# A change to a kernel

A Trainium2 kernel in raw Bass. Each change is traced through the code before it is run; then its result is given, and at the end why.

## The inputs

From the reference program:

~~~python
D_MODEL = 1024
BATCH = 1
SEQ = 256
DEPTH = 2
MEM_LEN = 256
RNN_WIDTH = D_MODEL
RNN_BLOCKS = 4
RNN_BLOCK = RNN_WIDTH // RNN_BLOCKS
CONV_WIDTH = 4
LRU_C = 8.0
HEAD_DIM = 64
N_Q_HEADS = D_MODEL // HEAD_DIM
N_KV_HEADS = 2
GROUP = N_Q_HEADS // N_KV_HEADS
ATTN_WIDTH = N_Q_HEADS * HEAD_DIM
KV_WIDTH = N_KV_HEADS * HEAD_DIM
WINDOW = 128
BLOCK = 128
ROPE_THETA = 500000.0
ROT_DIM = HEAD_DIM // 4
IN_COLS = 2 * RNN_WIDTH + ATTN_WIDTH + 2 * KV_WIDTH + 2 * D_MODEL
CROSS_HEADS = 4
CROSS_HEAD_DIM = D_MODEL // CROSS_HEADS
CROSS_WIDTH = CROSS_HEADS * CROSS_HEAD_DIM
D_FF = -(-8 * D_MODEL // (3 * 256)) * 256
LN_EPS = 1e-5
DEEPNORM_ALPHA = (2 * DEPTH) ** 0.25
DEEPNORM_BETA = (8 * DEPTH) ** -0.25
NEG_INF = -1e30
DEPTH_2 = 1
GRID_W = 64
CTX_LEN = 256
MIX_W = D_MODEL
NA_HEADS = 8
NA_HEAD_DIM = 64
NA_W = NA_HEADS * NA_HEAD_DIM
NA_KH = 8
NA_KW = 16
SGU_GROUPS = 8
SGU_W = MIX_W - NA_W
SGU_GROUP_DIM = SGU_W // SGU_GROUPS
SGU_CHUNK = 128
N_GROUPS = 4
def setup_inputs(seed=0):
    out = dict(first_inputs(seed))
    for name, value in second_inputs(seed + 1).items():
        if name != "x":
            out[name + "_2"] = value
    return out
def setup_inputs(seed=0):
    import zlib
    import numpy as np
    out = dict(_drawn_inputs(seed))
    spreads = {}
    factors = {'conv_b': 6.834,
     'b_rg': 42.13,
     'b_ig': 28.933,
     'sinks': 8.0,
     'q_gain_2': 8.0,
     'k_gain_2': 8.0,
     'rpb_2': 8.0,
     'sgu_ln_2': 200.0,
     'sgu_b_2': 200.0,
     'out_gain_2': 70.4,
     'rg_b_2': 200.0,
     're_b_2': 200.0,
     'rg_w_2': 5.676,
     're_w_2': 6.408,
     'w1_2': 4.788,
     'w3_2': 4.336,
     'w2_2': 4.396}
    for name, (base, spread) in spreads.items():
        noise = np.random.default_rng([zlib.crc32(name.encode()), seed]).standard_normal(out[name].shape)
        drawn = base * np.exp(spread * noise) if base else spread * noise
        out[name] = __import__('jax').numpy.asarray(drawn.astype(out[name].dtype))
    for name, factor in factors.items():
        out[name] = (out[name] * factor).astype(out[name].dtype)
    return out
~~~

## The kernel

This version passes the check below. Parts that the changes do not touch are left out, as marked.

~~~python
from contextlib import ExitStack
import numpy as np
import concourse.bass as bass
from concourse import mybir
F = mybir.dt.float32
R = mybir.dt.float32r
ALU = mybir.AluOpType
ACT = mybir.ActivationFunctionType
AX = mybir.AxisListType
S = 256
D = 1024
DEPTH = 2
# ... lines 13 to 17 left out
NEXP = 16
NFAR = NEXP - 2
# ... lines 20 to 27 left out
    def wide(name, l, col, rows=1024):
        for r in range(0, rows, 512):
            plan.append((name, l, r, 512, ((col, 512),)))
    def mlp(a, a2, b, l, n, split, beside=()):
# ... lines 32 to 81 left out
class Queue:
    def __init__(self, sem):
        self.sem, self.n, self.items, self.seen = sem, 0, [], {}
    def wait(self, tokens):
        for t in tokens:
            if t is None:
                continue
            if isinstance(t, list):
                self.wait(t)
                continue
            sem, value = t
            if self.seen.get(id(sem), 0) < value:
                self.seen[id(sem)] = value
                self.items.append(lambda e, sem=sem, value=value: e.wait_ge(sem, value))
    def put(self, fn, waits, inc=True):
        self.wait(waits)
        if inc:
            self.n += 1
            sem = self.sem
            self.items.append(lambda e: fn(e).then_inc(sem, 1))
            return (sem, self.n)
        self.items.append(fn)
        return None
    def last(self):
        return (self.sem, self.n)
def build(nc, ins, outs):
    ctx = ExitStack()
    with ctx:
        def sb(name, shape, dt=F):
            return ctx.enter_context(nc.sbuf_tensor(name, shape, dt))
        def sem(name):
            return ctx.enter_context(nc.semaphore(name))
        raw = sb("raw", [128, RAW, 2048])
        whs = sb("whs", [128, SPL, 2048], R)
        wls = sb("wls", [128, SPL, 2048], R)
        h = sb("h", [128, 2, D])
        P0 = [sb(f"P0{k}", [128, 8, S], R) for k in "hl"]
        P1 = [sb(f"P1{k}", [128, 8, S], R) for k in "hl"]
        memT = sb("memT", [128, 8, S])
        arena = sb("arena", [128, 6144])
        lnb = sb("lnb", [128, 2, D])
        ident = sb("ident", [128, 128])
        smask = sb("smask", [128, 256])
        rope = sb("rope", [128, 2, 2, 8])
        vec = sb("vec", [128, 2 * NVEC + 66])
        sink = sb("sink", [128, DEPTH, 16])
        sp8 = sb("sp8", [128, 2, 16])
        sm = sb("sm", [128, 704])
        mhalf = sb("mhalf", [128, 8])
        rw = sb("rw", [128, 8, 20])
        rwh = sb("rwh", [128, 8, 20], R)
        rwl = sb("rwl", [128, 8, 20], R)
        pos = sb("pos", [128, 2, 4])
        sel = sb("sel", [2, 128])
        row = sb("row", [2, 512])
        allone = sb("allone", [128, 128])
        flag = sb("flag", [128, 1], mybir.dt.int32)
        offi = sb("offi", [128, 16], mybir.dt.int32)
        tail_room = ctx.enter_context(ExitStack())
        tail = tail_room.enter_context(nc.sbuf_tensor("tail", [128, 10240 - 6144], F))
        end = tail_room.enter_context(nc.sbuf_tensor("end", [128, 16896 - 14336], F))
        mid_room = ctx.enter_context(ExitStack())
        mid = [mid_room.enter_context(nc.sbuf_tensor("mid", [128, 14336 - 10240], F))]
        banks = [ctx.enter_context(nc.psum_tensor(f"bank{i}", [128, 512], F)) for i in range(8)]
        PE, AC, VE, GP = (Queue(sem(n)) for n in ("s_pe", "s_act", "s_dve", "s_pool"))
# ... lines 147 to 152 stand in the diff
                n *= x
            home, o = next((x, o) for x, o in ((end, 14336), (mid[0], 10240), (tail, 6144), (arena, 0)) if off >= o)
            v = home[:, off - o:off - o + n]
            if len(shape) == 2:
                v = v.rearrange("p (a b) -> p a b", a=shape[0])
            if len(shape) == 3:
                v = v.rearrange("p (a b c) -> p a b c", a=shape[0], b=shape[1])
            return v
        def mm(out, lhsT, rhs, start, stop, *w, inc=False, skip=False):
            return PE.put(lambda e: e.matmul(out, lhsT, rhs, start=start, stop=stop, skip_group_check=skip), w, inc)
        def tr(out, in_, *w, inc=False):
            n = in_.shape[0]
            return PE.put(lambda e: e.transpose(out, in_, ident[0:n, 0:n]), w, inc)
        def act(out, in_, func, *w, bias=0.0, scale=1.0, acc=None):
            if acc is None:
                return AC.put(lambda e: e.activation(out, in_, func, bias=bias, scale=scale), w)
            return AC.put(lambda e: e.activation(out, in_, func, bias=bias, scale=scale, accum_out=acc), w)
        def tt(out, a, b, op, *w):
            return VE.put(lambda e: e.tensor_tensor(out, a, b, op), w)
        def ts(out, a, s1, s2, op0, op1, *w):
            if s2 is None:
                return VE.put(lambda e: e.tensor_scalar(out, a, s1, None, op0), w)
            return VE.put(lambda e: e.tensor_scalar(out, a, s1, s2, op0, op1), w)
        def stt(out, a, s, b, op0, op1, *w):
            return VE.put(lambda e: e.scalar_tensor_tensor(out, a, s, b, op0, op1), w)
        def red(out, a, op, *w):
            return VE.put(lambda e: e.tensor_reduce(out, a, AX.X, op), w)
        def vcopy(out, a, *w):
            return VE.put(lambda e: e.tensor_copy(out, a), w)
        def recip(out, a, *w):
            return VE.put(lambda e: e.reciprocal(out, a), w)
        def gtt(out, a, b, op, *w):
            return GP.put(lambda e: e.tensor_tensor(out, a, b, op), w)
        def bcast(ap, n):
            return bass.AP(ap.tensor, ap.offset, [list(x) for x in ap.ap] + [[0, n]])
        def bcast_mid(ap, n):
            d = [list(x) for x in ap.ap]
            return bass.AP(ap.tensor, ap.offset, [d[0], [0, n]] + d[1:])
        def load(dst, src, *w, s=None):
            q = sem(s)
            SP.wait(w)
            SP.items.append(lambda e: e.dma_start(dst, src).then_inc(q, 16))
            return (q, 16)
        def rows_of(ap, n, off=0):
            return bass.AP(ap.tensor, off, [[0, 128], [1, n]])
        def now():
            return [VE.last(), AC.last(), PE.last(), GP.last()]
        def f32(ap):
            return ap.bitcast(F)
# ... lines 202 to 205 left out
        def split(pair, src, *w, free=None, mul=None):
            hi, lo = pair
            a = act(hi, src, ACT.Copy, list(w), free, scale=1.0 if mul is None else mul)
            if mul is None:
                return tt(lo, src, f32(hi), ALU.subtract, a)
            return stt(lo, src, mul, f32(hi), ALU.mult, ALU.subtract, a)
# ... lines 212 to 217 left out
        for n, u in enumerate(plan):
            if u[0] not in WHOLE and (u[0] != "w_ada_2" or n in summed):
                split_no[n] = len(order)
                order.append(n)
        slots = [(whs[:, i, :], wls[:, i, :]) for i in range(SPL)]
        slot_of = {}
        used = [None] * SPL
        until = {SPL: [u[0] for u in plan].index("w1_2")}
        raw_free = [None] * NU
        raws, raw_first = [raw[:, i, :] for i in range(RAW)], [None] * RAW
# ... lines 228 to 234 stand in the diff
        def raw_of(n):
            return raws[raw_slot[n][0]]
# ... lines 237 to 246 stand in the diff
                raw_count[i] += 1
                raw_slot[n] = (i, raw_count[i])
                SP.items.append(lambda e, n=n, i=i, to=raws[i]: e.dma_start(to, ins["ws"][n]).then_inc(s_raw[i], 16))
        def split_half():
            i = state["split"]
            if i >= len(order) or order[i] >= state["dma"]:
                return False
            n = order[i]
            f = state["half"]
            if n in summed:
                tok = modulate_half(n, f)
                state["half"] = 1 - f
                if f:
                    state["split"] += 1
                    raw_free[n] = tok
                    emit_dma()
                return True
            if n not in slot_of:
                ready_ = [j for j, x in enumerate(used) if n < until.get(j, NU) and (x is None or spl_free[x] is not None)]
                if not ready_:
                    return False
                j = min(ready_, key=lambda j: NU if used[j] is None else used[j])
                free = state["start"] if used[j] is None else spl_free[used[j]]
                used[j] = i
                slot_of[n] = (j, free)
            j, free = slot_of[n]
            c = slice(f * 1024, (f + 1) * 1024)
            tok = split([x[:, c] for x in slots[j]], raw_of(n)[:, c], here(n), free=free)
            state["half"] = 1 - f
            if f:
                state["split"] += 1
                split_tok[n] = [split_tok[n], tok]
                raw_free[n] = tok
                emit_dma()
            else:
                split_tok[n] = tok
# ... lines 283 to 286 left out
        def feed(k):
            for _ in range(k):
                split_half()
        def take(name, k):
            while state["take"] in summed:
                state["take"] += 1
            n = state["take"]
# ... lines 294 to 339 left out
        def to_fm(src, t, ks, dst, *w, free=None, scale=None, shift=None, mul=None, tb=(7, 6), tmp=None, off=0, k0=0, early=False):
            tok, todo = [], []
# ... lines 342 to 381 left out
        def gemm_tm(name, srcs, bank_of, evac, cols=512, by_src=False, units=None, keep=False, fine=False, mid=None):
# ... lines 383 to 386 left out
            for ui, i in ([(u, i) for i in range(len(srcs)) for u in range(last + 1)] if by_src else
                          [(u, i) for u in range(last + 1) for i in range(len(srcs))]):
                n, w, tok = units[ui]
# ... lines 390 to 425 left out
        def smv(off, n):
            return sm[:, off:off + n]
        L = {"lnb": None, "P1": None, "h": [[c_h[0]], [c_h[1]]]}
# ... lines 429 to 478 left out
        A = {"row": None}
# ... lines 480 to 485 left out
        def modulate_quarters(c, b):
            for ui in range(2):
                n, w, tok = take("w_ada_2", 4)
# ... lines 489 to 497 left out
        def norm_turn(l, which, rs, gb, dst, free, first, b, b2):
# ... lines 499 to 501 left out
            if first is None:
                first = norm_fm(l, which, 0, rs, dst, free, False)
# ... lines 504 to 508 left out
            second = norm_fm(l, which, 1, rs, dst, free, False)
# ... lines 510 to 567 left out
        A_GATE = 10240
# ... lines 569 to 591 left out
        def mem_setup():
            M = {}
            toks = []
            for t in range(2):
                tok, p = to_fm(ctm[:, t, :], t, range(8), memT, c_mem, tb=(5, 4))
# ... lines 597 to 599 left out
        def mixer(l, ready, phase):
# ... lines 601 to 605 left out
            C = {}
# ... lines 607 to 659 left out
            def gates(name, dst, vb, key):
                n, w, tok = take(name, 8)
# ... lines 662 to 678 left out
            def recurrence():
                for f in range(8):
                    a1 = act(tn[:, f, :], ra[:, f, :], ACT.Tanh, C["r"], phase, c_sp,
                             scale=sp8[:, 0, 8 * l + f:8 * l + f + 1])
                    a2 = act(ra[:, f, :], ra[:, f, :], ACT.Exp, a1, scale=sp8[:, 1, 8 * l + f:8 * l + f + 1])
                    if f % 2:
                        s_ = slice(f - 1, f + 1)
                        g1 = gtt(gi[:, s_, :], gi[:, s_, :], xc[:, s_, :], ALU.mult, C["i"], conv[f], conv[f - 1])
                        g2 = tt(xc[:, s_, :], ra[:, s_, :], ra[:, s_, :], ALU.mult, a2, g1, C["gpe"])
# ... lines 688 to 703 left out
            def gate_evac(which, c):
                def evac(t, bank, m):
                    C["sg"] = act(sg[:, which, t, c * 512:(c + 1) * 512], bank[:, :], ACT.Tanh, m, phase, C["rot"],
                                  scale=0.5)
# ... lines 708 to 720 left out
            def attention():
# ... lines 722 to 726 left out
                tok = []
# ... lines 728 to 871 left out
            free = L["P1"]
# ... lines 873 to 880 left out
        def cross(l, C, xt):
# ... lines 882 to 897 left out
            def attend():
                pt = {}
                ptfree = [None, None]
                def scores(t, hp):
# ... lines 902 to 917 left out
                    for j in range(2):
                        X[(t, hp)] = ts(Pb[:, o + j, :], Pb[:, o + j, :], den[:, o + j:o + j + 1], None, ALU.mult, None, v)
# ... lines 920 to 930 left out
                def weigh(hd):
# ... lines 932 to 940 left out
                    a = split(part(P1, slice(None), slice(2 * hd, 2 * hd + 2)), ps, m, free=L["P1"])
# ... lines 942 to 957 left out
            at = attend()
            next(at)
            side.append(at)
            finish_side()
            gb = load_ln(l, 2)
            rs = {}
            oT = [[X[("o", hd)] for hd in range(2)], [X[("o", hd)] for hd in range(2, 4)]]
            src = [(P1, t, oT) for t in range(2)]
# ... lines 966 to 971 stand in the diff
            return norm_turn(l, 2, rs, gb, P0, xfree, early[0], 0, 1)
        def mlp(nch, up, down, ready, gate, held=True):
            hb = arr(0, 4, 256)
            sb_ = arr(1024, 4, 256)
            start = now()
            done = {}
            def turn_hidden(c):
# ... lines 979 to 985 left out
                a = split(part(P1, slice(None), slice(2 * p, 2 * p + 2)),
                          banks[7][:, :].rearrange("p (a b) -> p a b", a=2), m, free=[start, done.get(("B", c - 2))])
                bankfree[7] = [a]
                done[("hT", c)] = a
            def up_chunk(c):
                units = [take(up, 4) for _ in range(2)]
                for ui, t in ((0, 0), (0, 1), (1, 0), (1, 1)):
                    b = 4 + (2 * c + t) % 3
                    n, w, tok = units[ui]
                    for kk in range(4):
                        k = ui * 4 + kk
                        m = mm3(banks[b][:, :], part(P0, slice(None), k, slice(t * 128, (t + 1) * 128)),
                                part(w, slice(None), kk), k == 0, k == 7, tok,
# ... lines 999 to 1007 left out
                    a = act(sb_[:, i, :], banks[b][:, 0:256], ACT.Silu, m, start, done.get(("hid", c - 2, t)))
                    if gate is None:
                        v = tt(hb[:, i, :], sb_[:, i, :], banks[b][:, 256:512], ALU.mult, a, done.get(("tr", c - 2)))
                    else:
                        v = stt(hb[:, i, :], sb_[:, i, :], gate(c, t), banks[b][:, 256:512], ALU.mult, ALU.mult,
                                a, done.get(("tr", c - 2)))
                    bankfree[b] = [v]
                    done[("hid", c, t)] = v
                    if t == 1:
                        if c == nch - 1 and held:
                            state["hold"] = True
                        release(n, m)
                    tick()
            def down_chunk(c):
# ... lines 1022 to 1024 left out
                n, w, tok = take(down, 2)
                for t in range(2):
                    for hf in range(2):
                        b = 2 * hf + t
                        for k in range(2):
                            m = mm3(banks[b][:, :], part(P1, slice(None), 2 * p + k, slice(t * 128, (t + 1) * 128)),
                                    part(w, slice(None), k, slice(hf * 512, (hf + 1) * 512)), c == 1 and k == 0,
                                    c == nch and k == 1, tok, done[("hT", c - 1)],
                                    bankfree[b] if c == 1 else None, inc=(k == 1))
                        done[("acc", t, hf)] = m
                    if t == 0 and c == nch - 1 and held:
                        turn_hidden(c)
                        feed(2)
                done[("B", c - 1)] = m
                release(n, m)
                if c == nch - 1 and held:
                    feed(2)
# ... lines 1042 to 1047 stand in the diff
            L["P1"] = PE.last()
            return done
        sq = arr(4096, D)
        ctxr = memT[:, :, :].rearrange("p a b -> p (a b)").rearrange("p (t d) -> p t d", t=2)
        cn = []
        cT = []
        ss, rs_ = smv(200, 8), smv(208, 8)
        Q = {"sq": None}
        def rms_rows(i, src, n, dst, *w):
            a = act(sq[:, 0:n], src, ACT.Square, list(w), Q["ph"], Q["sq"], acc=ss[:, i:i + 1])
            Q["sq"] = a
            v = ts(ss[:, i:i + 1], ss[:, i:i + 1], 1.0 / n, EPS, ALU.mult, ALU.add, a)
            g = gtt(rs_[:, i:i + 1], ss[:, i:i + 1], mhalf[:, 0:1], ALU.pow, v)
            return ts(dst, src, rs_[:, i:i + 1], None, ALU.mult, None, g, list(w), Q["ph"])
        hT = [to_fm(h[:, t, :], t, range(8), P0, c_h[t])[0] for t in range(2)]
        pump()
# ... lines 1064 to 1070 stand in the diff
            if l == DEPTH - 1:
                Q["ph"] = now()
                def ctx_rows():
                    for t in range(2):
                        cn.append(rms_rows(2 + t, ctxr[:, t, :], D, ctxr[:, t, :], c_ctx))
                        yield
                side.append(ctx_rows())
# ... lines 1078 to 1080 left out
                def ctx_fm():
                    yield
                    for t in range(2):
                        for g in range(2):
                            c_ctxfm.append(to_fm(ctxr[:, t, :], t, range(4 * g, 4 * g + 4), cT, cn[t], A["cols", 0],
                                                 scale=cols[:, 24:32], shift=cols[:, 16:24], tb=(7,),
                                                 free=C["attn_end"], tmp=arr(5120, 1024))[0])
                            yield
                            yield
# ... lines 1090 to 1095 stand in the diff
            if l < DEPTH - 1:
                ln_all(rs, done)
                hT = norm_turn(l, 3, rs, gb, P0, PE.last(), None, 4, 5)
        ph = [L["P1"], c_ctxfm[-1], PE.last()]
        slots.append(tuple(p[:, :, :].rearrange("p a b -> p (a b)") for p in P1))
        used.append(None)
        state["start"] = [L["P1"]]
        gab = lnb
        rb = smv(400, 20)
        c_rb = [load(smv(400, 4), rows_of(ins["rg_b"], 4), C["attn_end"], s="d_rb0"),
                load(smv(404, 16), rows_of(ins["re_b"], 16), C["attn_end"], s="d_rb1")]
        xs = arr(0, 2, D)
# ... lines 1108 to 1118 left out
        feed(1)
        for t in range(2):
            v = ts(ss[:, t:t + 1], ss[:, t:t + 1], 1.0 / D, EPS, ALU.mult, ALU.add, R_[t])
            R_[t] = gtt(rs_[:, t:t + 1], ss[:, t:t + 1], mhalf[:, 0:1], ALU.pow, v)
        feed(1)
        for t in range(2):
            xn.append(ts(xs[:, t, :], h[:, t, :], rs_[:, t:t + 1], None, ALU.mult, None, R_[t], ph))
        c_gab = [load(gab[:, i, :], rows_of(ins["b_ada"], D, o), L["lnb"], s=f"d_gab{i}")
                 for i, o in enumerate((2048, 5120))]
        feed(2)
        kT, vt, qT = arr(6144, 4, 512), arr(8192, 4, 512), arr(5120, 4, 256)
        sqb = arr(4096, 512)
# ... lines 1131 to 1133 left out
        ub, vb = arr(14336, 2, 512), arr(15872, 2, 512)
        Z = {}
        def rms_heads(i, bank, m, dst, gain, kcol):
            ps = bank[:, :].rearrange("p (a b) -> p a b", a=8)
            a = act(sqb, bank[:, :], ACT.Square, m, ph, Z.get("sq", Q["sq"]))
            s8, r8 = smv(216 + 8 * (i % 2), 8), smv(232 + 8 * (i % 2), 8)
            v = red(s8, sqb.rearrange("p (a b) -> p a b", a=8), ALU.add, a)
# ... lines 1141 to 1160 left out
        def x_fm():
            for t in range(2):
                xT[t] += to_fm(xs[:, t, :], t, range(8), P0, xn[t], scale=cols[:, 8:16], shift=cols[:, 0:8],
                               free=ph, tb=(5, 4), tmp=arr(5120, 1024))[0]
# ... lines 1165 to 1208 left out
        def attention2():
            ex, pt = {}, {}
            sfree, ptfree = [None] * 4, [None] * 3
            items = [(t, hd) for t in range(2) for hd in range(8)]
# ... lines 1213 to 1300 left out
        def gate_u(t):
            m, free = Z["um", t]
# ... lines 1303 to 1352 left out
        for c in range(2):
            state["slow"] = c == 1
            if c == 0:
                cst = arr(2048, 384)
                c_cst = load(cst, ins["cst"], Q["ph"], s="d_cst")
# ... lines 1358 to 1360 left out
        for t in range(2):
            fT.append(to_fm(xs[:, t, :], t, range(8), P0, xn_[t], scale=cols[:, 40:48], shift=cols[:, 32:40],
                            free=[yfree, A["cols", 1]], tmp=arr(A_GATE, 1024))[0])
# ... lines 1364 to 1370 left out
        rows = [p[:, :, :].rearrange("p a b -> p (a b)").rearrange("p (t d) -> p t d", t=2) for p in P1]
# ... lines 1372 to 1382 left out
        gate = smv(424, 32)
# ... lines 1384 to 1403 left out
        v = tt(t16, lg[:, :, 4:20].rearrange("p a (b c) -> p a b c", b=4), bcast(oh, 4), ALU.mult, v)
        for g in range(4):
            v = vcopy(w4, t16[:, :, 0, :], v) if g == 0 else tt(w4, w4, t16[:, :, g, :], ALU.add, v)
        v = red(s1, w4, ALU.max, v)
        inv = smv(550, 2)
        v = softmax4(e4, w4, inv, v)
        v = tt(e4, e4, bcast(inv, 4), ALU.mult, v)
        v = first_max(o1, e4, v)
        v = stt(w4, o1, -2.0, e4, ALU.mult, ALU.add, v)
        v = first_max(o2, w4, v)
        v = tt(o1, o1, o2, ALU.add, v)
        def spread(dst, e_, v):
            p0 = list(e_.ap[0])
            a = bass.AP(e_.tensor, e_.offset, [p0, [4, 2], [0, 4], [1, 4]])
            b = bass.AP(oh.tensor, oh.offset, [p0, [4, 2], [1, 4], [0, 4]])
            return tt(dst.rearrange("p (t g e) -> p t g e", t=2, g=4), a, b, ALU.mult, v)
        mask, slot, cmax, gs = smv(336, 32), smv(368, 32), smv(552, 1), smv(304, 16)
        vm = spread(mask, o1, v)
        v = tt(o1, o1, e4, ALU.mult, vm)
        v = red(s1, o1, ALU.add, v)
        v = recip(s2, s1, v)
        v = tt(s2, s2, ptop, ALU.mult, v)
        v = tt(o1, o1, bcast(s2, 4), ALU.mult, v)
        v_gate = spread(gate, o1, v)
        state["slow"] = False
        tri, ones, iota = cst[:, 0:128], cst[:, 128:256], cst[:, 256:384]
        for dst, pairs in ((0, ((tri, 0),)), (1, ((ones, 0), (tri, 1))), (2, ((ones, 0), (ones, 1)))):
            for j, (a, t) in enumerate(pairs):
                m = mm(banks[4][:, 16 * dst:16 * dst + 16], a, mask[:, 16 * t:16 * t + 16], j == 0, j == len(pairs) - 1,
                       vm, c_cst, bankfree[4], inc=(j == len(pairs) - 1))
        v = stt(slot, banks[4][:, 0:32], 1.0, mask, ALU.add, ALU.mult, m)
        v1_ = red(cmax, banks[4][:, 32:48], ALU.max, m)
        bankfree[4] = [v, v1_]
        cnt, ends, begins, place = smv(96, 16), smv(112, 16), smv(128, 16), smv(144, 32)
        first, second = smv(176, 2), smv(178, 2)
        c_ = vcopy(cnt, banks[4][:, 32:48], m)
        bankfree[4] = [v, v1_, c_]
        d_ = VE.put(lambda e: e.tensor_tensor_scan(ends, ones[:, 0:16], cnt, 0.0, ALU.mult, ALU.add), [c_, c_cst])
        d_ = tt(begins, ends, cnt, ALU.subtract, d_)
        v_off = vcopy(offi[:, :], begins, d_)
        v_flag = ts(flag[:, :], cmax, 128.0, None, ALU.is_le, None, v1_)
        place3 = place.rearrange("p (t e) -> p t e", t=2)
        d_ = tt(place3, mask.rearrange("p (t e) -> p t e", t=2), bcast_mid(begins, 2), ALU.mult, v_off)
        d_ = tt(place, place, slot, ALU.add, d_, v)
        a_ = red(first, place3, ALU.max, d_)
        d_ = red(second, place3, ALU.add, d_)
# ... lines 1450 to 1456 stand in the diff
                    o = fo[2 * n + t]
                    v = tt(o, banks[2 * n + t][:, :], gab[:, 1, s_], ALU.mult, done[("acc", t, n)], A["rows", 1])
                    v = tt(h[:, t, s_], h[:, t, s_], o, ALU.add, v, T.get(("h", t)))
                SP.wait([v])
                SP.items.append(lambda e, t=t: e.dma_start(outs[0][0, t * 128:(t + 1) * 128, :], h[:, t, :])
                                .then_inc(s_out, 16))
            SP.wait([c_sel])
            SP.items.append(lambda e: e.wait_ge(s_out, 32))
        mid_room.close()
        tail_room.close()
        Pm = sb("Pm", [128, 2, 128], R)
# ... lines 1468 to 1474 stand in the diff
        landing = sb("landing", [128, 2, 2048])
        start = now()
        Back = sb("Back", [128, 2, 256], R)
        def sparse():
            hb, sb_ = arr(0, 2, 256), arr(1024, 2, 256)
            T, done = {}, {}
            xall = [arr(2432, 5, 640), memT[:, :, :].rearrange("p a b -> p (a b)")[:, 0:1920].rearrange("p (a b) -> p a b", a=3)]
            count = arr(5632, 512)
            parts = ((0, 0, 5), (1, 5, 8))
            def g_(*key):
                return T.get(key)
            def onehot(e):
                for t in range(2):
                    T["P", e] = ts(Pm[:, t, :], iota, slot[:, 16 * t + e:16 * t + e + 1], None, ALU.is_equal, None,
                                   v_slot, c_cst, start, g_("PT", e - 1))
            def gather():
                z = [GP.put(lambda e, x=x: e.memset(x[:, :, 512:640], 0.0), [start]) for x in xall]
                for j in range(4):
                    n_ = ts(count[:, j * 128:(j + 1) * 128], iota, float(128 * j + 1), None, ALU.add, None, c_cst, start)
                for t in range(2):
                    p_ = ts(Pall[:, t, :], count, first[:, t:t + 1], None, ALU.is_equal, None, n_, v_place, start)
                    p_ = stt(Pall[:, t, :], count, second[:, t:t + 1], f32(Pall[:, t, :]), ALU.is_equal, ALU.add, p_)
                for k in range(8):
                    for i in range(4):
                        t, p = i // 2, i % 2
                        m = mm(banks[k][:, :], rows[p][:, t, k * 128:(k + 1) * 128], Pall[:, t, :], i == 0, i == 3,
# ... lines 1501 to 1504 left out
                    T["all", k] = v
                T["zero"], T["rows"] = z, m
# ... lines 1507 to 1510 left out
            def begin(q, e):
                q.items.append(lambda g: begin_at.__setitem__(
                    (id(q), e), g.value_load(offi[0:1, e:e + 1], min_val=0, max_val=512)))
            def pick(e):
                begin(AC, e)
                begin(VE, e)
                for i, k0, k1 in parts:
                    hi, lo = part(x_of(e), slice(None), slice(k0, k1))
                    def place_of(q, i=i):
                        return xall[i][:, :, bass.ds(begin_at[id(q), e], 128)]
                    a = AC.put(lambda g, hi=hi, at=place_of: g.activation(hi, at(AC), ACT.Copy, bias=0.0, scale=1.0),
                               [[T["all", k] for k in range(k0, k1)], T["zero"], p0_free, T["rows"], g_("up", e - 2)])
                    v = VE.put(lambda g, hi=hi, lo=lo, at=place_of: g.tensor_tensor(lo, at(VE), f32(hi), ALU.subtract),
# ... lines 1524 to 1553 stand in the diff
                    GP.wait([T["wr", NFAR - 1], T["wr", NFAR - 2], T["idx", i], T["x", NEXP - 1, 0], T["x", NEXP - 1, 1]])
                    GP.items.append(lambda g, i=i: g.indirect_dma_start(
# ... lines 1556 to 1565 stand in the diff
            def turn_onehot(e):
                for t in range(2):
                    tr(banks[7][:, 256 + t * 128:384 + t * 128], f32(Pm[:, t, :]), T["P", e], bankfree[7])
                for t in range(2):
                    m = mm(banks[7][:, 0:1], f32(Pm[:, t, :]), gate[:, 16 * t + e:16 * t + e + 1], t == 0, t == 1,
                           v_gate, inc=(t == 1))
                T["PT", e] = m
                a = act(back(e % 2), banks[7][:, 256:512].rearrange("p (a b) -> p a b", a=2), ACT.Copy, m, start)
                T["B", e] = a
                a = act(gs[:, e:e + 1], banks[7][:, 0:1], ACT.Copy, m)
                T["gs", e] = a
                bankfree[7] = [a]
            def up(c):
                e, i, b = c // 2, c % 2, (4, 5, 0)[c % 3]
                for ui, (n, w, tok) in enumerate([take("w1_2", 4) for _ in range(2)]):
                    for kk in range(4):
                        k = 4 * ui + kk
                        m = mm3(banks[b][:, :], part(x_of(e), slice(None), k), part(w, slice(None), kk),
# ... lines 1584 to 1593 stand in the diff
                if e < NFAR:
                    v = tt(hb[:, i, :], sb_[:, i, :], banks[b][:, 256:512], ALU.mult, w)
                else:
                    v = stt(hb[:, i, :], sb_[:, i, :], gs[:, e:e + 1], banks[b][:, 256:512], ALU.mult, ALU.mult, w,
                            T["gs", e])
                bankfree[b] = [v]
                T["hid", c] = v
                release(n, m)
                feed(1)
            def turn_hidden(c):
                i = c % 2
                for k in range(2):
                    m = tr(banks[7][:, k * 128:(k + 1) * 128], hb[:, i, k * 128:(k + 1) * 128], T["hid", c],
                           bankfree[7], inc=(k == 1))
                T["tr", c] = m
                v = split(part(hid, slice(None), slice(2 * i, 2 * i + 2)),
                          banks[7][:, 0:256].rearrange("p (a b) -> p a b", a=2), m, free=[T["rows"], g_("dn", c - 2)])
                bankfree[7] = [v]
                T["hT", c] = v
            def down(c):
                e, i = c // 2, c % 2
                n, w, tok = take("w2_2", 2)
                for hf in range(2):
                    b = ((6, 4) if e == NEXP - 1 else (3, 6) if e % 2 else (2, 1))[hf]
                    cols_ = slice(hf * 512, (hf + 1) * 512)
                    for k in range(2):
                        m = mm3(banks[b][:, :], part(hid, slice(None), 2 * i + k),
                                part(w, slice(None), k, cols_), i == 0 and k == 0, i == 1 and k == 1, tok,
                                T["hT", c], bankfree[b] if i == 0 and k == 0 else None, inc=(k == 1))
                    if i and e < NFAR:
                        v = act(Y[e % 2][:, cols_], banks[b][:, :], ACT.Copy, m, start, g_("wr", e - 2))
                    elif i:
                        v = split(part(Yp, slice(None), cols_), banks[b][:, :], m, free=[start, g_("sc", e - 1)])
                    if i:
                        bankfree[b] = [v]
                        T["y", e, hf] = v
                T["dn", c] = m
                release(n, m)
                if i and e < NFAR:
                    write(e)
            def scatter(e):
                for hf in range(2):
                    for t in range(2):
                        b = 2 * hf + t
                        for p in range(2):
                            m = mm(banks[b][:, :], back(e % 2)[:, t, :], Yp[p][:, hf * 512:(hf + 1) * 512],
                                   e == NFAR and p == 0, e == NEXP - 1 and p == 1, T["y", e, hf], T["B", e],
                                   bankfree[b] if e == NFAR else None, inc=(p == 1))
                        done[("acc", t, hf)] = m
                T["sc", e] = m
            raws.extend(landing[:, i, :] for i in range(2))
# ... lines 1645 to 1650 stand in the diff
            used[SPL], state["start"] = None, T["rows"]
            pick(0)
            feed(4)
            pick(1)
            state["slow"] = True
            feed(2)
            for c in range(2 * NEXP):
                e = c // 2
                up(c)
                if c == 2:
                    places()
                if c == 2 * NFAR - 4:
                    onehot(NFAR)
                if c == 2 * NFAR - 2:
                    turn_onehot(NFAR)
# ... lines 1666 to 1676 stand in the diff
                feed(1)
                if c == 2 * NFAR:
                    fetch()
            turn_hidden(2 * NEXP - 1)
            scatter(NFAR)
            down(2 * NEXP - 1)
            scatter(NEXP - 1)
            finish(done, T)
        def dense():
            finish(mlp(2 * NEXP, "w1_2", "w2_2", fT, lambda c, t: gate[:, 16 * t + c // 2:16 * t + c // 2 + 1],
                       held=False))
        engines = (SP, AC, VE, PE, GP)
        for q in engines:
            q.wait([v_flag])
        saved = [(q.n, dict(q.seen), q.items) for q in engines]
        kept = (dict(state), list(raw_free), list(spl_free), dict(split_tok), [list(b) for b in bankfree],
                list(used), dict(slot_of), list(raw_used), list(raw_count), dict(raw_slot))
        ways = []
        for way in (sparse, dense):
            for q, (n, seen, _) in zip(engines, saved):
                q.n, q.seen, q.items = n, dict(seen), []
# ... lines 1698 to 1705 left out
            raw_used[:], raw_count[:] = kept[7], kept[8]
# ... lines 1707 to 1711 left out
            assert state["take"] == NU
            ways.append([q.items for q in engines])
        for q, (_, _, items) in zip(engines, saved):
            q.items = items
        def run(e, i):
            for f in engines[i].items:
# ... lines 1718 to 1747 left out
    for i, (name, l, r, rows, runs) in enumerate(plan):
# ... lines 1749 to 1793 left out
def kernel(**inputs):
# ... lines 1795 to 1799 left out
    for name, a in _layout(inputs).items():
        a = np.ascontiguousarray(a)
        arrays[f"in_{name}_dram"] = a
        ins[name] = nc.dram_tensor(f"in_{name}_dram", a.shape, _mybir.dt.from_np(a.dtype), kind="ExternalInput").ap()
# ... lines 1804 to 1807 left out
~~~

## The check

Each version is built for the chip and then run in the instruction-level simulator with its race detector on. The run must end, and the outputs must be finite and agree with the reference within bounds. A version can fail by a data race, a semaphore race, a deadlock, NaN or inf, wrong values, a read of memory that it has not written, or a refusal by the build. The simulator fills memory that was never written with NaN and refuses most reads of bytes that still belong to an earlier tile.

## Change 1, to the kernel above

~~~diff
--- before.py
+++ after.py
@@ -147,6 +147,9 @@
         SP = Queue(None)
         s_raw = [sem(f"s_raw{i}") for i in range(RAW + 2)]
         s_out = sem("s_out")
+        yd = nc.dram_tensor("ydram", (512, 1024), F).ap()
+        s_yd = sem("s_yd")
+        c_yd = (s_yd, 64)
         def arr(off, *shape):
             n = 1
             for x in shape:
@@ -228,7 +231,7 @@
         raw_used, raw_count, raw_slot = [None] * RAW, [0] * RAW, {}
         spl_free = [None] * len(order)
         split_tok = {}
-        state = {"start": None, "half": 0, "slow": False, "dma": 0, "split": 0, "take": 0, "pace": 1, "n": 0, "hold": False}
+        state = {"start": None, "half": 0, "slow": False, "dma": 0, "split": 0, "take": 0, "pace": 1, "n": 0, "hold": False, "loose": False}
         def here(n):
             i, count = raw_slot[n]
             return (s_raw[i], 16 * count)
@@ -237,10 +240,11 @@
         def emit_dma():
             while state["dma"] < NU:
                 n = state["dma"]
+                age = [-1 if x is None else x for x in raw_used]
                 free = [i for i, x in enumerate(raw_used) if x is None or raw_free[x] is not None]
-                if not free:
+                if not free or not (state["loose"] or min(age) == min(age[i] for i in free)):
                     return
-                i = min(free, key=lambda i: -1 if raw_used[i] is None else raw_used[i])
+                i = min(free, key=lambda i: age[i])
                 state["dma"] += 1
                 SP.wait([raw_first[i] if raw_used[i] is None else raw_free[raw_used[i]]])
                 raw_used[i] = n
@@ -966,6 +970,7 @@
             gemm_tm("co_w", src, lambda i: i, res_evac(rs, 0))
             state["hold"] = True
             early = []
+            state["loose"] = True
             gemm_tm("co_w", src, lambda i: 2 + i, res_evac(rs, 1), by_src=True,
                     mid=lambda: early.append(norm_fm(l, 2, 0, rs, P0, xfree, True)))
             L["P1"] = PE.last()
@@ -1042,6 +1047,8 @@
                 tick()
             for c in range(nch):
                 up_chunk(c)
+                if held and c:
+                    state["loose"] = False
                 if c:
                     down_chunk(c)
             down_chunk(nch)
@@ -1064,7 +1071,7 @@
         c_sp = softplus_setup()
         c_rws = split((rwh[:, :, :], rwl[:, :, :]), rw[:, :, :], c_rw)
         for l in range(DEPTH):
-            C, tok = mixer(l, hT, now())
+            C, tok = mixer(l, hT, now() + ([c_yd] if l else []))
             if l == DEPTH - 1:
                 c_ctx = load(ctxr, ins["ctx"].rearrange("a (t p) d -> p (a t) d", p=128), C["attn_end"], s="d_ctx")
             tok = cross(l, C, tok)
@@ -1090,6 +1097,10 @@
                 side.append(ctx_fm())
             gb = load_ln(l, 3)
             A["start", l] = now()
+            if l == 0:
+                GP.wait([GP.put(lambda e: e.memset(arr(2048, 1024), 0.0), A["start", l])])
+                for i in range(4):
+                    GP.items.append(lambda e, i=i: e.dma_start(yd[128 * i:128 * i + 128, :], arr(2048, 1024)).then_inc(s_yd, 16))
             done = mlp(NFC, "ffn_wi", "ffn_wo", tok, None)
             rs = {}
             N = {}
@@ -1450,7 +1461,7 @@
         v_place = tt(second, second, first, ALU.subtract, a_, d_)
         v_slot = ts(slot, slot, -1.0, None, ALU.add, None, v, v_place)
         def finish(done, T={}):
-            fo = [arr(4096 + 512 * i, 512) for i in range(4)]
+            fo = [arr((0 if T else 4096) + 512 * i, 512) for i in range(4)]
             for t in range(2):
                 for n in range(2):
                     s_ = slice(n * 512, (n + 1) * 512)
@@ -1468,7 +1479,7 @@
         Pall = sb("Pall", [128, 2, 512], R)
         Y = [sb(f"Y{i}", [128, 1024]) for i in range(2)]
         Yp = [sb(f"Yp{k}", [128, 1024], R) for k in "hl"]
-        yd = nc.dram_tensor("ydram", (NFAR * 128, 1024), F).ap()
+        toi = sb("toi", [128, 16], mybir.dt.int32)
         idx = [sb(f"idx{i}", [128, 1], mybir.dt.int32) for i in range(4)]
         s_y = [sem(f"s_y{i}") for i in range(2)]
         s_g = [sem(f"s_g{i}") for i in range(4)]
@@ -1524,30 +1535,30 @@
                                [a, T["zero"], [T["all", k] for k in range(k0, k1)], g_("up", e - 2)])
                     T["x", e, i] = v
             def places():
-                at, hit = smv(144, 32), smv(456, 32)
-                at3, hit3, gate3 = (x.rearrange("p (t e) -> p t e", t=2) for x in (at, hit, gate))
-                base, both, valid = smv(96, 16), smv(660, 4), smv(668, 4)
-                v = ts(base, iota[:, 0:16], 128.0, None, ALU.mult, None, v_slot, c_cst)
-                v = tt(at3, mask.rearrange("p (t e) -> p t e", t=2), bcast_mid(base, 2), ALU.mult, v)
-                v = tt(at, at, slot, ALU.add, v)
-                a = red(both[:, 0:2], at3, ALU.max, v)
-                v = red(both[:, 2:4], at3, ALU.add, v)
-                v = stt(both[:, 2:4], both[:, 2:4], float(NEXP - 2), both[:, 0:2], ALU.add, ALU.subtract, v, a)
-                g = tt(hit3, at3, bcast(both[:, 0:2], 16), ALU.is_equal, v)
+                hit, lane = smv(456, 32), smv(672, 1)
+                hit3, gate3 = (x.rearrange("p (t e) -> p t e", t=2) for x in (hit, gate))
+                for i, w in enumerate((first, second)):
+                    v = ts(smv(660, 2), w, -1.0, None, ALU.add, None, v_place, T.get(("idx", 1)))
+                    for t in range(2):
+                        T["idx", 2 * i + t] = vcopy(idx[2 * i + t][:, :], smv(660 + t, 1), v)
+                g = tt(hit3, place3, bcast(first, 16), ALU.is_equal, v_place)
                 g = tt(hit, hit, gate, ALU.mult, g, v_gate)
                 g1 = red(share[:, 0:2], hit3, ALU.add, g)
                 g2 = red(share[:, 2:4], gate3, ALU.add, v_gate)
-                g = tt(share[:, 2:4], share[:, 2:4], share[:, 0:2], ALU.subtract, g1, g2)
-                v = ts(valid, both, float(128 * NFAR), None, ALU.is_lt, None, v)
-                T["share"] = tt(share, share, valid, ALU.mult, g, v)
-                v = tt(both, both, valid, ALU.mult, v)
-                for i in range(4):
-                    T["idx", i] = vcopy(idx[i][:, :], both[:, i:i + 1], v)
+                T["share"] = tt(share[:, 2:4], share[:, 2:4], share[:, 0:2], ALU.subtract, g1, g2)
+                p = red(lane, tri, ALU.add, c_cst)
+                p = ts(lane, lane, -1.0, 127.0, ALU.mult, ALU.add, p)
+                v = ts(hit[:, 0:16], cnt, lane, None, ALU.is_le, None, p, g1)
+                v = ts(hit[:, 0:16], hit[:, 0:16], 1e6, lane, ALU.mult, ALU.add, v)
+                v = tt(hit[:, 0:16], hit[:, 0:16], begins, ALU.add, v)
+                T["to"] = vcopy(toi[:, :], hit[:, 0:16], v)
             share = smv(664, 4)
             far = [arr(2432 + 1024 * i, 1024) for i in range(3)] + [memT[:, 0:4, :].rearrange("p a b -> p (a b)")]
             def write(e):
-                GP.wait([T["y", e, 0], T["y", e, 1]])
-                GP.items.append(lambda g: g.dma_start(yd[e * 128:(e + 1) * 128, :], Y[e % 2][:, :]).then_inc(s_y[e % 2], 16))
+                GP.wait([T["y", e, 0], T["y", e, 1], T["to"], c_yd])
+                GP.items.append(lambda g: g.indirect_dma_start(
+                    yd[:, :], bass.IndirectOffsetOnAxis(ap=toi[:, e:e + 1], axis=0), Y[e % 2][:, :], None,
+                    bounds_check=511, oob_is_err=False).then_inc(s_y[e % 2], 16))
                 T["wr", e] = (s_y[e % 2], 16 * (e // 2 + 1))
             def fetch():
                 for i in (0, 2, 1, 3):
@@ -1556,10 +1567,10 @@
                         far[i], None, yd[:, :], bass.IndirectOffsetOnAxis(ap=idx[i][:, :], axis=0)).then_inc(s_g[i], 16))
             def combine(t):
                 a, b = far[t], far[2 + t]
-                v = ts(a, a, share[:, t:t + 1], None, ALU.mult, None, (s_g[t], 16), T["share"])
+                v = act(a, a, ACT.Identity, (s_g[t], 16), T["share"], scale=share[:, t:t + 1])
                 v = stt(b, b, share[:, 2 + t:3 + t], a, ALU.mult, ALU.add, (s_g[2 + t], 16), v)
-                v = tt(b, b, gab[:, 1, :], ALU.mult, v, A["rows", 1])
-                T["h", t] = tt(h[:, t, :], h[:, t, :], b, ALU.add, v)
+                v = gtt(b, b, gab[:, 1, :], ALU.mult, v, A["rows", 1])
+                T["h", t] = gtt(h[:, t, :], h[:, t, :], b, ALU.add, v)
             def back(b):
                 return Back[:, b, :].rearrange("p (a b) -> p a b", a=2)
             hid = [Pall[:, p, :].rearrange("p (a b) -> p a b", a=4) for p in range(2)]
@@ -1584,10 +1595,9 @@
                                 k == 0, k == 7, tok, T["x", e, ui], bankfree[b] if k == 0 else None, inc=(kk == 3))
                     if ui == 0:
                         release(n, m)
-                        feed(1)
                         if c:
                             turn_hidden(c - 1)
-                        feed(1)
+                        feed(2)
                 T["up", e] = m
                 a = act(sb_[:, i, :], banks[b][:, 0:256], ACT.Silu, m, start, g_("hid", c - 2))
                 w = [a, g_("tr", c - 2)]
@@ -1645,6 +1655,7 @@
             raw_first.extend([start] * 2)
             raw_used.extend([None] * 2)
             raw_count.extend([0] * 2)
+            state["loose"] = True
             emit_dma()
             gather()
             until.clear()
@@ -1666,11 +1677,11 @@
                     onehot(NFAR + 1)
                 if c == 2 * NFAR:
                     turn_onehot(NFAR + 1)
-                if c >= 2 * NEXP - 2:
-                    combine(c % 2)
                 feed(1)
                 if c:
                     down(c - 1)
+                if c >= 2 * NEXP - 2:
+                    combine(c % 2)
                 feed(1)
                 if c % 2 == 0 and 2 <= e + 1 < NEXP:
                     pick(e + 1)
~~~

### Trace

1. Hunks in order.
 - `yd` becomes 512x1024 DRAM, created early, with semaphore `s_yd` and token `c_yd = (s_yd, 64)`.
 - `state` gains "loose"; `emit_dma` gains `age` and a refusal when the oldest raw slot is not free.
 - `cross` sets loose; `mlp` clears it from c = 1 when `held`; `sparse` sets it.
 - The layer 1 mixer phase gains `c_yd`.
 - At l = 0, GP memsets arr(2048,1024) and issues four DMAs into `yd`.
 - `finish` places `fo` at 0 for sparse. `toi` [128,16] int32 is added.
 - `places` computes idx, share and toi from place/first/second/cnt/begins/gate (sm 96..179, 424..487, 660..672).
 - `write` becomes an indirect scatter. `combine` spreads over AC, VE and GP, and moves after `down`.
 - In `up`, a feed moves behind `turn_hidden`.

2. Zeroing. `GP.wait([GP.put(memset, A["start", l])])` makes GP wait on its own memset before the DMAs. Each of the four adds 16: 16, 32, 48, 64. Do four DMAs sharing one semaphore let a wait pass early? The Trainium skill's DMA page warns that intermediate counts say nothing about which bytes landed, but the only value waited is 64, the complete total. Rows 0..511 are all covered by 128*i, i = 0..3. The lambdas call `arr` late, but offset 2048 always selects `arena`, which no room closes.

3. Who else touches arena 2048..3071 until `c_yd`? A["start",0] = now() covers earlier VE, AC, PE and GP work. `mlp` has hb at 0..1023 and sb_ at 1024..2047. `sq` is at 4096. The layer 1 mixer receives `now() + [c_yd]`, and `Queue.wait` recurses into lists, so writers that wait `phase` are ordered. The `ln_all` and `norm_turn` scratch is in omitted lines, so it stays unproved. `cst` at 2048 is loaded on `Q["ph"]`, taken after layer 1's mixer, whose AC instructions wait `phase`; that is ordered through AC.

4. `emit_dma`. An unused slot has age -1 and is in `free`, so first fills proceed. In strict mode, with units 0, 1, 2 held and 1 free, min(age) = 0 against 1: return. When unit 0 frees, `split_half` calls `emit_dma`, which loops through 0 and then 1. Units are loaded in rising n in both modes. In strict mode one held unit, if it is the oldest, is enough to hold back the refill; `take` and `release` are partly omitted and RAW is not printed, so a stall is not excluded here. SP waits now follow release order more closely than before, which forms no new cycle in the printed lines. Dense starts from `kept`, whose state has loose False after layer 1's mlp.

5. Space. The closed rooms return 16384 + 10240 + 16384 = 43008 bytes. The new tensors are Pm 1024, Pall 4096, Y 8192, Yp 8192, idx 16, landing 16384, Back 2048 and toi 64: 40016. Padding four idx to 32 bytes adds 112. They fit inside the returned space.

6. Indices. slot is (exclusive rank + 1)*mask, and place = begins + rank + 1. `first` is the larger and `second` the sum less it, both in 1..512. `v = ts(smv(660, 2), w, -1.0...)` gives 0..511. The second trip overwrites 660 only after `T.get(("idx", 1))`, the last VE copy of the first trip. idx 0,1 hold first and 2,3 hold second, which agrees with far[t] and far[2+t].

7. Destinations. Is `lane` the partition number? The onehot compares `iota` with the 0-based slot, so `tri` is strict: row k has ones at m > k, and its sum is 127-k. Then -1*(127-k)+127 = k. `cnt <= lane` marks unused lanes. They get 1e6 + lane + begins, exact below 2^24 and past `bounds_check=511` with `oob_is_err=False`. A used lane gets begins + lane, and x_of(e) is the 128-column window starting at begins[e], so Y row lane is that token. With cnt = 0 every lane is skipped; with cnt = 128 none is.

8. Is the old `valid` mask needed? Experts 14 and 15 are never written to `yd`; their rows are the zeros of step 2. share times 0 is 0, and those experts come through `scatter`. Experts 0..13 have rows packed disjointly. The fetch therefore reads written, finite rows only.

9. share. hit = (place3 == first)*gate; unselected place is 0 and first is at least 1, so exactly one expert matches. g1 is its gate; g2 - g1 is the other. hit[:,0:16] is reused only after `g1`. cnt and begins are no longer overwritten, since the old `base` and `at` writes are gone. 672 lies inside the 704 columns of sm.

10. Order of `write`. At c = 2, `places()` comes before `down(1)`, so T["to"] exists for `write(0)`. Each write waits both Y halves, "to" and `c_yd`. s_y[e%2] counts 16*(e//2+1); Y[e] on AC waits wr e-2, so two increments on one semaphore are never in flight together. The last values are 112 on each. At c = 28 `down(27)` issues write(13), then pick(15), then `fetch` waits wr 13 and 12: no cycle.

11. Do writes e and e+1 race in `yd`? Nothing waits between them: write(1) does not wait wr 0. The real rows are begins[0]..begins[0]+cnt[0]-1 against begins[1] onward, which never meet. The access pattern named is `yd[:, :]` for both, so only a checker that ignores indices would call it a conflict. Against the zeroing DMAs `c_yd` orders them, and against the gathers the wr tokens do. The Trainium skill does not say how a checker resolves index lists; by actual bytes there is no race.

12. `combine`. AC scales far[t] after s_g[t] and share, with a [128,1] scale pointer, which ACTIVATE takes. VE stt waits s_g[2+t] and AC. GP multiplies by gab after v and A["rows",1], then adds into h after its own semaphore; the Trainium skill's GPSIMD page wants such a wait between Pool instructions where cores cross, and here one stands anyway. All operands are SBUF. At c = 30 AC waits on gathers queued on GP at c = 28, and GP's combine items come behind fetch, so no loop forms.

13. `finish`. fo at 0..2047 overlaps hb 0..511 and sb_ 1024..1535. Each write waits done["acc"], set by scatter(15), after the hidden transposes and the last Silu and product. far at 2432..5503 stays clear of fo, so the GP reads cannot meet it. The h add waits T["h", t] from GP. Dense has empty T and keeps 4096. In `up`, moving `feed` changes no bank: turn_hidden still waits bankfree[7].

14. Weighing. No printed line yields a certain fault. The riskiest new access is the unordered indirect scatters into `yd`; `v = tt(hit[:, 0:16], hit[:, 0:16], begins, ...)` with the bounds check keeps their rows apart. Behind it come the unseen scratch at arena 2048 during layer 0 and the strict raw order. The forecast is a pass, with a data race as the likeliest alternative.

Verdict before the run: it passes the check (chance of passing: 77 in 100).

### Result

The version passed the check. It also gave the right result on a Trainium2 chip.

## Why change 1 passed

A near version failed with a data race:

~~~text
RaceCondition: Single-core race (core 0)
WRITE(arena) without proper synchronization with prior op READ(arena) which is Pool instruction #71, but this WRITE is only synchronized with Pool instructions through #65.
Prior Instruction I-8572 :  PL TensorTensor wait:S[s_pool]>=47 out=[dt.float32@h_set:[[2048, 128], [1, 1024]]] in=[dt.float32@h_set:[[2048, 128], [1, 1024]], dt.float32@arena_set+4480:[[6144, 128], [1, 1024]]] op=AluOpType.add  update:S[s_pool]++1
[cut]
~~~

From that version to this one (the hunks that bear on the fault; 5 others are left out):

~~~diff
--- before.py
+++ after.py
@@ -1455,5 +1462,5 @@
         v_slot = ts(slot, slot, -1.0, None, ALU.add, None, v, v_place)
         def finish(done, T={}):
-            fo = [arr(4096 + 512 * i, 512) for i in range(4)]
+            fo = [arr((0 if T else 4096) + 512 * i, 512) for i in range(4)]
             for t in range(2):
                 for n in range(2):
~~~

The easiest break is the scratch `fo` in `finish`. `combine` now ends on Pool with `gtt(h[:, t, :], h[:, t, :], b, ALU.add, v)`, and for t = 0 that reads `far[2]`, arena words 4480 to 5503. The first write of `finish` is `tt(o, banks[2 * n + t][:, :], gab[:, 1, s_], ...)`. It waits only for `done[("acc", t, n)]` and `A["rows", 1]`; `T.get(("h", t))` is waited for by the next instruction. Nothing orders that write behind the Pool read. The line that keeps it right is `fo = [arr((0 if T else 4096) + 512 * i, 512) ...]`: sparse scratch lies at 0 to 2047, clear of `far` from 2432.

The near version kept `arr(4096 + 512 * i, 512)`. Its `fo[0]` covers 4096 to 4607 and meets `far[2]` in 4480 to 4607. The message prints the reader as an add over `arena_set+4480`, 1024 long, into `h`: I-8572, Pool #71, with the writer synchronized only through #65. The writer is not named; likely it is the write of `fo[0]`. The rule comes from the message: a write needs a synchronized order after another engine's read. Before the change the add was a VE `tt`, and the scratch write's wait for `done[("acc", t, n)]` covered it: `scatter(15)` waits for `T["y", 15, hf]`, a VE split into `Yp` that comes after the add. The near version on a chip: not run.

The trace in hindsight. The forecast was right. Step 13 decided it: "far at 2432..5503 stays clear of fo, so the GP reads cannot meet it" is exactly what the near version lacked.

Step 9 is false in "cnt and begins are no longer overwritten": the removed `base` covered 96 to 111, which is `cnt`, and `at` covered 144 to 175, which is `place`. `begins`, at 128 to 143, was not touched by either. Step 4 is also wrong in "SP waits now follow release order more closely than before": outside the loose stretches a freed slot now waits until the oldest one is free, so the waits follow load order, while before the change any freed slot was refilled at once.

Step 3 left layer 0 scratch in omitted lines, and step 4 rested partly on omitted `take`/`release` and an unprinted RAW. Step 11 left open how the checker treats indexed scatters. For this version the pass settles all three in the checker.

To carry over. When work is moved to another engine, list the buffers it now reads there and check that each later writer of those bytes is ordered behind those reads, by a wait on that engine or through another engine, or uses other bytes; a wait on the following instruction does not protect the first write.
